# A change to a kernel

A Trainium2 kernel in raw Bass. Each change is traced through the code before it is run; then its result is given, and at the end why.

## The inputs

From the reference program:

~~~python
D_MODEL = 2048
BATCH = 1
SEQ = 256
DEPTH = 1
DEC_BATCH = 8
DEC_SEQ = 1
PAST_LEN = 2048
PAGE_SIZE = 128
EPS = 1e-6
MIX_WIDTH = D_MODEL
GLA_WIDTH = MIX_WIDTH // 2
GDN_WIDTH = MIX_WIDTH - GLA_WIDTH
GLA_HEADS = 4
GLA_DV = GLA_WIDTH // GLA_HEADS
GLA_DK = GLA_DV // 2
GLA_KW = GLA_HEADS * GLA_DK
GLA_GATE_RANK = 16
GLA_GATE_TEMP = 16.0
GDN_HEADS = 8
GDN_DV = GDN_WIDTH // GDN_HEADS
GDN_DK = GDN_DV
GDN_KW = GDN_HEADS * GDN_DK
GDN_VW = GDN_HEADS * GDN_DV
GDN_CONV_DIM = 2 * GDN_KW + GDN_VW
CONV_W = 4
CHUNK = 64
N_MEM = 256
XA_HEADS = 4
XA_HD = D_MODEL // XA_HEADS
D_FF = ((8 * D_MODEL + 767) // 768) * 256
IN_SIZES = (GLA_KW, GLA_KW, GLA_WIDTH, GLA_WIDTH, GLA_GATE_RANK, GDN_CONV_DIM, GDN_VW, GDN_HEADS, GDN_HEADS)
IN_COLS = sum(IN_SIZES)
kernel_name = "hybrid_gla_gdn_memory_decoder"
~~~

The reference program's inputs, by name, type and shape:

~~~text
x_prompt: float32 [1, 256, 2048]
x_sample: float32 [8, 1, 2048]
mem_prompt: float32 [1, 256, 2048]
cache_mem_k: float32 [1, 8, 256, 4, 512]
cache_mem_v: float32 [1, 8, 256, 4, 512]
state_gla: float32 [1, 8, 4, 128, 256]
state_gdn: float32 [1, 8, 8, 128, 128]
state_conv: float32 [1, 8, 3, 3072]
g_mix: float32 [1, 2048]
w_in: float32 [1, 2048, 7200]
gla_w_gate2: float32 [1, 16, 512]
gla_b_gate: float32 [1, 512]
gla_g_out: float32 [1, 256]
gdn_conv_w: float32 [1, 4, 3072]
gdn_a_log: float32 [1, 8]
gdn_dt_bias: float32 [1, 8]
gdn_g_out: float32 [1, 128]
w_out: float32 [1, 2048, 2048]
g_xattn: float32 [1, 2048]
g_mem: float32 [1, 2048]
xa_w_q: float32 [1, 2048, 2048]
xa_w_k: float32 [1, 2048, 2048]
xa_w_v: float32 [1, 2048, 2048]
xa_w_o: float32 [1, 2048, 2048]
g_ffn: float32 [1, 2048]
ffn_w_gate: float32 [1, 2048, 5632]
ffn_w_up: float32 [1, 2048, 5632]
ffn_w_down: float32 [1, 5632, 2048]
g_final: float32 [2048]
~~~

## The kernel

This version passes the check below. Parts that the changes do not touch are left out, as marked.

~~~python
from contextlib import ExitStack
import concourse.bass as bass
from concourse import mybir
F32 = mybir.dt.float32
R32 = mybir.dt.float32r
U32 = mybir.dt.uint32
ACT = mybir.ActivationFunctionType
ALU = mybir.AluOpType
AX_X = mybir.AxisListType.X
ds = bass.ds
P = 128
D = 2048
KT = D // P
T = 256
NB = 8
# ... lines 16 to 83 left out
def build(nc, a, o):
# ... lines 85 to 87 left out
    with ExitStack() as ctx:
# ... lines 89 to 93 left out
        def place(name, shape, dt, at=None):
            n = 4
            for d in shape[1:]:
                n *= d
            if at is None:
                at = Here.at
                Here.at += (n + 31) // 32 * 32
            return nc.alloc_sbuf_tensor_at(name, shape, dt, offset=at)
# ... lines 102 to 107 left out
        LEVELS0 = Here.at
# ... lines 109 to 123 left out
        w_hi = [place(f"w_hi{b}", [P, KT, P], R32) for b in range(2)]
        w_lo = [place(f"w_lo{b}", [P, KT, P], R32) for b in range(2)]
        A0 = Here.at
        act_hi = place("act_hi", [P, KT, TT], R32)
        act_lo = place("act_lo", [P, KT, TT], R32)
        M0 = Here.at
        cv = place("cv", [P, CT, TT], F32)
        gla = place("gla", [P, 32, TT], F32)
        S0 = Here.at
        strip = place("strip", [P, TT], F32)
        tail = place("tail", [P, 11, CT], F32)
        PRE0 = Here.at
        pre = place("pre", [P, 2, CW - 1 + TT], F32)
        G0 = Here.at
        cst = place("cst", [P, CT, 3 * NB], F32)
        cacc = place("cacc", [P, 2, TT], F32)
        B0 = Here.at
        xrows = place("xrows", [P, NC, D], F32, M0)
        xsrow = place("xsrow", [NB, D], F32, M0 + 16384)
        gmix = place("gmix", [KT, P], F32, M0 + 24576)
        grows = place("grows", [87 - KT, P], F32, M0 + 40960)
        cwrows = place("cwrows", [CW * CT, P], F32, M0 + 41472)
        crows = place("crows", [3 * NB, CT * P], F32, M0 + 28672)
        xsq = place("xsq", [P, 4, TT], F32, M0 + 43008)
        UNIT = 16 * P * 4
        gE = [place(f"gE{b}", [P, GH, T], F32, X0 + 4096 + 4096 * b) for b in range(2)]
        gst = place("gst", [P, NB, GH, GDV], F32, C0 + UNIT)
        A1 = C0 + UNIT + 32768
        gq = [place(f"gq{b}", [P, GH, T], F32, B0 + 8192 * b) for b in range(2)]
        gk = [place(f"gk{b}", [P, GH, T], F32, B0 + 8192 * b + 4096) for b in range(2)]
        gb = place("gb", [P, GH, T], F32, X0)
        gsc = place("gsc", [P, GH * NC, P], F32, X0 + 12288)
        gkd = place("gkd", [P, GH, T], F32, B0)
        gkdt = place("gkdt", [P, GH * NC, P], F32, B0 + 8192)
        gqd = place("gqd", [P, GH, P], F32, B0 + 4096)
        gs1 = place("gs1", [P, GH, GDV], F32, B0)
        gsf = place("gsf", [P, GH, GDV], F32, B0 + 12288)
        gz = place("gz", [P, GH, TT], F32, X0 + 4096)
        gaz = place("gaz", [P, GH, TT], F32, X0 + 8320)
        w2 = place("w2", [RANK, GH * GDK], F32, X0 + 12544)
        tails = place("tails", [4 * CT, 3, P], F32, PRE0)
        gvt = place("gvt", [P, NC, GH * GDV], F32, X0 + 4096)
        gvrow = place("gvrow", [NB, GH * GDV], F32, A1)
        ges = place("ges", [P, GH, NB], F32, CONVW0)
        gqe = place("gqe", [P, GH * NB, GH * NB], F32, C0)
        grow = place("grow", [P, GDV], F32, C0 + 4096)
        gkq = place("gkq", [P, GH, NB], F32, G0 + 256)
        gks = place("gks", [P, GH, NB], F32, CONVW0 + 128)
        gel = place("gel", [P, GH, 1], F32, G0 + 512)
        got = place("got", [P, 8, NB], F32, G0 + 544)
        U = place("U", [P, 16, P], F32, C0 + 2 * UNIT)
        LtD = place("LtD", [P, 16, 64], F32, C0)
        T64 = place("T64", [P, 16, 64], F32, C0)
        Tp = place("Tp", [P, 16, BLOCK], F32, C0 + 6144)
        Yd = place("Yd", [P, 16, 64], F32, C0 + 3 * UNIT)
        Z64 = place("Z64", [P, 16, 64], F32, C0 + 3 * UNIT)
        Yp = place("Yp", [P, 16, BLOCK], F32, C0 + 3 * UNIT + 4096)
        Up = place("Up", [P, 16, BLOCK], F32, C0 + 3 * UNIT + 6144)
        low = place("low", [P, P], F32, LEVELS0)
        packed = place("packed", [P, 6, BLOCK], F32, LEVELS0 + 6 * 4 * P)
        strip_of = place("strip_of", [P, 4], F32, LEVELS0 + 6 * 4 * P + 6 * 4 * BLOCK)
        parity = place("parity", [P, 2], F32, LEVELS0 + 6 * 4 * P + 6 * 4 * BLOCK + 32)
        Lt = place("Lt", [P, 16, P], F32, C0 + 4 * UNIT)
        QK = place("QK", [P, 16, P], F32, C0 + 5 * UNIT)
        ktok = place("ktok", [P, 16, P], F32, C0 + 6 * UNIT)
        vb = place("vb", [P, 16, P], F32, C0 + 7 * UNIT)
        rlen = place("rlen", [P, 16, TT], F32, B0 - 8 * TT)
        bst = place("bst", [P, NB, HB, P], F32, RAW0)
        EG = place("EG", [P, HB, P], F32, B0)
        kbg = place("kbg", [P, HB, P], F32, B0 + 4096)
        nw = place("nw", [P, HB, P], F32, B0 + 8192)
        bs1 = place("bs1", [P, HB, P], F32, B0 + 12288)
        uu = place("uu", [P, 16, P], F32, S0)
        bsf = place("bsf", [P, HB, P], F32, B0)
        urow = place("urow", [HB * NB, P], F32, B0 + 4096)
        sbc = place("sbc", [P, 320], F32, C0 + UNIT + 5120)
        sdiag = place("sdiag", [NB, 2, NB, HB], F32, C0 + 8 * UNIT)
        skq = place("skq", [P, NB, HB], F32, C0 + 8 * UNIT + 512)
        su = place("su", [P, NB, HB], F32, C0 + 8 * UNIT)
        gdk0 = place("gdk0", [P, 2, NB * HB], F32, C0 + 8 * UNIT + 256)
        gdk = place("gdk", [P, 2, NB * HB], F32, M0 + 83456 + 64)
        so = place("so", [P, NB, HB], F32, C0 + UNIT + 7168)
        skq2 = place("skq2", [P, NB, HB], F32, C0 + UNIT + 7680)
        srow = place("srow", [P, P], F32, B0 + 6144)
        sqk = cv[:, 16:24, 0:T]
        nsq = gla[:, 8:16, :]
        osq = cv[:, 8:16, :]
        TILE = 4 * TT
        oa_hi = place("oa_hi", [P, KT // 2, TT], R32, M0 + 32 * TILE)
        oa_lo = place("oa_lo", [P, KT // 2, TT], R32, M0 + 24 * TILE)
        ob_hi = place("ob_hi", [P, KT // 2, TT], R32, M0 + 8 * TILE)
        ob_lo = place("ob_lo", [P, KT // 2, TT], R32, M0 + 16 * TILE)
        ow_hi = place("ow_hi", [P, KT, TT], R32, M0)
        ow_lo = place("ow_lo", [P, KT, TT], R32, M0 + 4 * KT * TT)
        Q0 = M0 + 8 * KT * TT
        q = place("q", [P, KT, TT], F32, Q0)
        kT = place("kT", [P, KT, NM], F32, Q0 + 4 * KT * TT)
        vm = place("vm", [P, 2, D], F32, Q0 + 4 * KT * (TT + NM))
        mrows = place("mrows", [P, 2, D], F32, Q0 + 4 * KT * (TT + NM))
        R1 = Q0 + 4 * KT * (TT + NM) + 8 * D
        pick_row = place("pick_row", [P, NB], R32, R1)
        q_hi = place("q_hi", [P, XH, 4, 2, NB], R32, SSQ0)
        q_both = place("q_both", [P, XH, 4, 2, NB], F32, SSQ0)
        q_rows = place("q_rows", [P, 2, XD], R32, LEVELS0)
        mt = [kT[:, 14 + b, :].rearrange("p (c d) -> p c d", c=2) for b in range(2)]
        early = [kT[:, 4 * b:4 * b + 4, :].rearrange("p (m k) n -> p m (k n)", m=2) for b in range(EARLY)]
        ring = [place(f"ring{b}", [P, 2, XD], F32, A0 + 4096 * b) for b in range(RING)]
        pr = place("pr", [P, XH, KT // XH * TT], F32, Q0)
        prT = place("prT", [P, XH, KT // XH * NM], F32, Q0 + 4 * KT * TT)
        sc_s = sq[:, 0, 0:2 * NB * XH].rearrange("p (m n) -> p m n", m=2)
        p_s = sq[0:NB * XH, 1, 0:NM]
        spread = place("spread", [P, 2, XH, NB * NB], F32, LEVELS0)
        orow = place("orow", [P, XD], F32, Q0 + 4 * KT * TT + 4 * (KT // XH * NM - XD))
        ff_hi = place("ff_hi", [P, HALF_K, TT], R32, M0)
        ff_lo = place("ff_lo", [P, HALF_K, TT], R32, M0 + 4 * HALF_K * TT)
        F0 = M0 + 8 * HALF_K * TT
        g_s = place("g_s", [P, 2, TT], F32, F0)
        u_s = place("u_s", [P, 2, TT], F32, F0 + 8 * TT)
        f_s = place("f_s", [P, 2, TT], F32, F0 + 16 * TT)
        yT = place("yT", [P, 4, TT], F32, A0)
        yrows = place("yrows", [P, NC, D], F32, F0 + 24 * TT)
        ysrow = place("ysrow", [NB, D], F32, A0 + 17408)
        piece = place("piece", [P, 1024], F32, F0 + 24 * TT + 8 * D)
        piece_row = place("piece_row", [P, 1024], F32, F0 + 24 * TT + 8 * D + 4096)
        x_keep = nc.dram_tensor("x_keep", [P, KT * TT], F32, kind="Internal").ap()
        new_rows = nc.dram_tensor("new_rows", [2 * NB, 1024], F32, kind="Internal").ap()
        ps = ctx.enter_context(nc.psum_tensor("ps", [P, 8, 512], F32))
        W4 = 4
        raw_landed = [[sem(f"raw_landed{b}{m}") for m in range(2)] for b in range(2)]
        hi_split = sem("hi_split")
        lo_split = sem("lo_split")
        units_done = sem("units_done")
        acc_free = sem("acc_free")
        rows_landed = sem("rows_landed")
        crows_landed = sem("crows_landed")
        xrows_landed = sem("xrows_landed")
        mrows_landed = sem("mrows_landed")
        second_half_landed = sem("second_half_landed")
        gmix_landed = sem("gmix_landed")
        consts_ready = sem("consts_ready")
        cols_turned = sem("cols_turned")
        cols_ready = sem("cols_ready")
        x_turned = sem("x_turned")
        x_ready = sem("x_ready")
        x_split = sem("x_split")
        pool_order = sem("pool_order")
        sq_ready = sem("sq_ready")
        ssq_zero = sem("ssq_zero")
        m_taken = sem("m_taken")
        x_taken = sem("x_taken")
        kv_out = sem("kv_out")
        scalars_landed = sem("scalars_landed")
        tails_out = sem("tails_out")
        ff_split = sem("ff_split")
        dve_credit = sem("dve_credit")
        ring_landed = [sem(f"ring_landed{b}") for b in range(RING)]
        q_halved = sem("q_halved")
        q_turned = sem("q_turned")
        q_kept = sem("q_kept")
        k_turned = sem("k_turned")
        mt_ready = sem("mt_ready")
        columns_ready = sem("columns_ready")
        gla_done = sem("gla_done")
        srow_done = sem("srow_done")
        gla_gated = sem("gla_gated")
        o_gated = sem("o_gated")
        o_hi = sem("o_hi")
        sx_copied = sem("sx_copied")
        rows_copied = sem("rows_copied")
# ... lines 293 to 487 left out
        for name in ("turned scalars prep gla_pre gla_exp gla_lvl gla_scored gla_picked gla_turned "
# ... lines 489 to 491 left out
                     "gdn_kbg gdn_f gdn_e gdn_out half_hi half_lo half_done o_mixed bst_landed gdn_sx gdn_sbc gdn_sval "
                     "gdn_ub gdn_u norm_sq norm_sum norm_rb silu_g o_ready tails_copied "
# ... lines 494 to 497 left out
        def W(eng, name, n):
            eng.wait_ge(N[name], n)
# ... lines 500 to 597 left out
        def _(sp):
# ... lines 599 to 642 left out
            sp.wait_ge(srow_done, 1)
# ... lines 644 to 828 left out
        def _(pe):
# ... lines 830 to 1009 left out
            def on_state(step):
                m = step // 4
                for h in (2 * (step % 4), 2 * (step % 4) + 1):
                    for j in range(NB // 2):
                        mm = pe.matmul(ps[32 * j:32 * j + 32, 1, 0:P], sqk[:, 2 * j + m, 32 * h:32 * h + 32],
                                       bst[:, 2 * j + m, h, :], start=m == 0 and h == 0, stop=m == 1 and h == HB - 1)
                if step == NB - 1:
                    mm.then_inc(srow_done, 1)
            def norm_sum(t):
                pe.matmul(ps[:, NORM_BANK[t], 0:TT], ones[:, :], nsq[:, 2 * t, :], start=True, stop=False)
                pe.matmul(ps[:, NORM_BANK[t], 0:TT], ones[:, :], nsq[:, 2 * t + 1, :], start=False, stop=True)\
                  .then_inc(N["norm_sum"], 1)
# ... lines 1022 to 1038 left out
            pe.wait_ge(rows_copied, 1)
            for e in range(2):
                mm = turn(ps[:, 5, 256 + e * P:256 + (e + 1) * P], grow[:, e * P:(e + 1) * P])
            mm.then_inc(N["gla_turned"], 1)
            def sample_rows():
                pe.wait_ge(rows_copied, 2)
                turn(ps[:, 1, 192:320], srow[:, :])
                W(pe, "gdn_sx", 1)
                for m in range(2):
                    pe.matmul(ps[:, 1, m * 64:(m + 1) * 64], ones[0:NB, :],
                              sdiag[:, m, :, :].rearrange("p b h -> p (b h)"), start=True, stop=True)
                pe.matmul(ps[:, 1, 2 * 64:3 * 64], ones[:, :], skq[:, :, :].rearrange("p b h -> p (b h)"),
                          start=True, stop=True).then_inc(N["gdn_sbc"], 1)
            def first_product(half):
                for i in range(4):
                    at = block_of(i)
                    mm = pe.matmul(ps[at, HALF_BANK[half], 0:8 * BLOCK], ident[at, at], Lt[at, 8 * half:8 * half + 8, at],
                                   start=True, stop=True)
                mm.then_inc(N["tyuy_done"], 1)
            def left_product(l, half):
                W(pe, "inv_ready", ready(l - 1, half))
                if l == 2:
                    W(pe, "y_copied", picked(1, half))
                for n in range(8):
                    v = 8 * half + n
                    for p in range(2):
                        at = rows_of(p)
                        mm = pe.matmul(ps[at, HALF_BANK[half], n * BLOCK:(n + 1) * BLOCK], LtD[at, v, :], Tp[at, v, :],
                                       start=True, stop=True)
                mm.then_inc(N["y_done"], 1)
            def right_product(l, half):
                W(pe, "y_copied", picked(l, half))
                for n in range(8):
                    v = 8 * half + n
                    for p in range(2):
                        at = rows_of(p)
                        mm = pe.matmul(ps[at, HALF_BANK[half], n * BLOCK:(n + 1) * BLOCK], Yd[at, v, :], Up[at, v, :],
                                       start=True, stop=True)
                mm.then_inc(N["tyuy_done"], 1)
            def left_of_blocks(half):
                W(pe, "inv_ready", ready(SQUARE_LEVELS, half))
                for n in range(8):
                    v = 8 * half + n
                    for i in (0, 2):
                        mm = pe.matmul(block_ps(i + 1, half, n), Lt[block_of(i), v, block_of(i + 1)], Tp[block_of(i), v, :],
                                       start=True, stop=True)
                mm.then_inc(N["y_done"], 1)
            def right_of_blocks(half):
                W(pe, "y_copied", picked(SQUARE_LEVELS + 1, half))
                for n in range(8):
                    v = 8 * half + n
                    pe.matmul(block_ps(1, half, n), Up[block_of(1), v, :], Yp[block_of(1), v, :], start=True, stop=True)
                    for i in (0, 2):
                        mm = pe.matmul(block_ps(i, half, n), Yp[block_of(i + 1), v, :], Up[block_of(i + 1), v, :],
                                       start=True, stop=True)
                mm.then_inc(N["tyuy_done"], 1)
            def left_of_halves(half):
                W(pe, "inv_ready", ready(SQUARE_LEVELS + 1, half))
                W(pe, "u_spread", 3 * half + 2)
                for n in range(8):
                    v = 8 * half + n
                    mm = pe.matmul(ps[64:P, HALF_BANK[half], 64 * n:64 * n + 64], Lt[0:64, v, 64:P], T64[0:64, v, :],
                                   start=True, stop=True)
                mm.then_inc(N["y_done"], 1)
            def right_of_halves(half):
                W(pe, "y_copied", picked(LEVELS - 1, half))
                W(pe, "u_spread", 3 * half + 3)
                for n in range(8):
                    v = 8 * half + n
                    mm = pe.matmul(ps[0:64, HALF_BANK[half], 64 * n:64 * n + 64], Z64[64:P, v, :], U[64:P, v, 64:P],
                                   start=True, stop=True)
                mm.then_inc(N["tyuy_done"], 1)
            def first_outputs(g):
                W(pe, "inv_ready", ready(LEVELS - 1, g))
                for n in range(4):
                    h = 4 * g + n
                    pe.matmul(unit_ps(g, n), kbg[:, h, :], U[:, 2 * h + 1, :], start=True, stop=True)
                    mm = pe.matmul(unit_ps(2 + g, n), U[:, 2 * h, :], vb[:, 2 * h, :], start=True, stop=True)
                mm.then_inc(N["gdn_f"], 1)
            W(pe, "gdn_lt", 1)
# ... lines 1119 to 1131 stand in the diff
            norm_sum(1)
            left_product(2, 0)
            norm_sum(2)
# ... lines 1135 to 1161 stand in the diff
                W(pe, "gdn_kbg", 2 + g)
                for n in range(4):
                    h = 4 * g + n
                    pe.matmul(unit_ps(4 + g, n), ktok[:, 2 * h, :], uu[:, 2 * h, :], start=True, stop=True)
                    mm = pe.matmul(unit_ps(6 + g, n), uu[:, 2 * h, :], QK[:, 2 * h, :], start=True, stop=True)
                mm.then_inc(N["gdn_f"], 1)
            for g in range(2):
                W(pe, "gdn_e", g + 3)
                for n in range(4):
                    h = 4 * g + n
                    pe.matmul(unit_ps(g, n), U[:, 2 * h + 1, :], vb[:, 2 * h + 1, :], start=True, stop=False)
                    mm = pe.matmul(unit_ps(g, n), nw[:, h, :], bs1[:, h, :], start=False, stop=True)
                mm.then_inc(N["gdn_f"], 1)
            W(pe, "gdn_sval", 1)
            turn(ps[0:NB * HB, 2, 0:P], su[:, :, :].rearrange("p b h -> p (b h)")).then_inc(N["gdn_u"], 1)
            for g in range(2):
                W(pe, "gdn_e", g + 5)
                for n in range(4):
                    h = 4 * g + n
                    pe.matmul(unit_ps(4 + g, n), bs1[:, h, :], cv[:, h, P:T], start=True, stop=False)
                    pe.matmul(unit_ps(4 + g, n), uu[:, 2 * h + 1, :], QK[:, 2 * h + 1, :], start=False, stop=True)
                    mm = pe.matmul(unit_ps(6 + g, n), ktok[:, 2 * h + 1, :], uu[:, 2 * h + 1, :], start=True, stop=True)
                mm.then_inc(N["gdn_f"], 1)
            def head_sums(g):
                ph = PH["w_out"]
                W(pe, "norm_sq", g + 2)
                banks = (acc(ph, 2), acc(ph, 3)) if g == 0 else (4, 5)
                for t in range(4):
                    mm = pe.matmul(ps[:, banks[t // 2], (t % 2) * T:(t % 2 + 1) * T], ones[:, :], osq[:, 4 * g + t, 0:T],
                                   start=True, stop=True)
                if g == 1:
                    mm = pe.matmul(ps[:, 6, 0:64], ones[:, :], osq[:, :, T:TT], start=True, stop=True)
                mm.then_inc(N["norm_sum"], 1)
            W(pe, "o_ready", 2)
            W(pe, "gdn_ub", 1)
            head_sums(0)
            half_products(pe, 0, 0, 0, 4)
            head_sums(1)
            half_products(pe, 0, 0, 4, 8)
            W(pe, "norm_rb", GH + 1 + 1)
            half_products(pe, 2, 0)
            half_products(pe, 1, 0)
            half_products(pe, 3, 0)
            W(pe, "o_ready", 4)
            for u in range(4):
                half_products(pe, u, 1)
            with pe.Fori(1, PH["w_out"].loops) as i:
                for u in range(4):
                    out_products(pe, i, u)
            pe.wait_ge(acc_free, PH["x_q"].t0 + ACC_CREDIT)
            def first_even(h):
                p = KEYS_AT[QUERY_AT[h]][0] if h else 0
                return p + p % 2
            def turn_query(h):
                pe.wait_ge(q_halved, h + 1 + 1)
                if h:
                    W(pe, "s_dot", first_even(h) - 2 + 1 + 2)
                for d in range(4):
                    mm = turn(ps[0:2 * NB, 6, d * P:(d + 1) * P], q_both[:, h, d, :, :].rearrange("p m b -> p (m b)"))
                mm.then_inc(q_turned, 1)
            def spread_query(n):
                W(pe, "s_dot", n + 1)
                for h in range(XH):
                    if n == first_even(h):
                        pe.wait_ge(q_kept, h + 1)
                h, b = n // NB, n % NB
                mm = pe.matmul(ps[:, 6 + n % 2, :], pick_row[:, b:b + 1].broadcast_to([P, P]), q_rows[:, h % 2, :],
                               start=True, stop=True)
                mm.then_inc(N["s_qb"], 1)
            def turn_keys(g):
                rows_wait(pe, 0, g)
                if g:
                    W(pe, "att_pT", g)
                pe.wait_ge(k_kept, 2 * g + 2)
                for d in range(4):
                    for c in range(2):
                        mm = turn(ps[:, 4 + d // 2, (d % 2) * NM + c * P:(d % 2) * NM + (c + 1) * P],
                                  vm[:, c, g * XD + d * P:g * XD + (d + 1) * P])
                mm.then_inc(k_turned, 1)
            def scores(h):
# ... lines 1242 to 1322 left out
            for j in range(KT):
                if j == 4:
                    pe.wait_ge(rows_copied, 3)
# ... lines 1326 to 1406 left out
        def _(act):
# ... lines 1408 to 1457 left out
            def run_with_pieces(half, take, nxt):
                ph = PH[f"gu{half}"]
                def step(i, u, store, more):
# ... lines 1461 to 1466 left out
                for u in range(4):
                    step(0, u, False, True)
                with act.Fori(1, NB) as i:
                    for u in range(4):
                        step(i, u, True, True)
                for u in range(4):
                    step(NB, u, True, False)
                for i in range(NB + 1, ph.loops - 1):
                    for u in range(4):
                        step(i, u, False, False)
# ... lines 1477 to 1587 left out
                act.activation(gkdt[:, 4 * m:4 * m + 4, :], heads_of(4 + m), ACT.Copy).then_inc(N["gla_tok"], 1)
            for m in range(2):
                act.activation(gvt[:, 0, m * 512:(m + 1) * 512], ps[:, 6 + m, :], ACT.Copy).then_inc(N["gla_tok"], 1)
            W(act, "gla_turned", 2)
            for m in range(2):
                act.activation(gvt[:, 1, m * 512:(m + 1) * 512], ps[:, 2 + m, :], ACT.Copy).then_inc(N["gla_tok"], 1)
            W(act, "gla_turned", 3)
            for m in range(2):
                act.activation(gvrow[:, m * 512:(m + 1) * 512], ps[0:NB, 6 + m, :], ACT.Copy).then_inc(N["gla_tok"], 1)
            W(act, "gla_mm", 1)
            for m in range(2):
                ins = act.activation(gs1[:, 2 * m:2 * m + 2, :], ps[:, m, :].rearrange("p (h v) -> p h v", h=2), ACT.Copy)
            ins.then_inc(N["gla_s"], 1)
            act.wait_ge(acc_free, PH["w_out"].t0 + ACC_CREDIT)
            for m in range(2):
                v = gla[:, 16 + 8 * m:24 + 8 * m, :]
                act.activation(v, v, ACT.Silu).then_inc(N["silu_g"], 1)
            def keys_taken(g):
                W(act, "gdn_turned", g + 1)
                act.activation(ktok[:, 4 * g:4 * g + 4, :], heads_of(TURN_BANK[g]), ACT.Copy).then_inc(N["gdn_ktok"], 1)
            keys_taken(0)
            W(act, "silu_g", 2)
            for e in range(2):
                v = gla[:, 16 + e:24:2, :]
                act.activation(v, v, ACT.Copy, scale=cols[:, GAIN_GLA + e:GAIN_GLA + e + 1]).then_inc(N["silu_g"], 1)
            for g in range(1, 4):
                keys_taken(g)
            v = gla[:, 24:32, :]
            act.activation(v, v, ACT.Copy, scale=cols[:, GAIN_GDN:GAIN_GDN + 1]).then_inc(N["silu_g"], 1)
            def rows_taken():
                W(act, "gla_smm", 2)
                act.activation(grow[:, :], ps[:, 5, 0:GDV], ACT.Copy).then_inc(rows_copied, 1)
            def decay_exps(g):
                W(act, "gdn_dmin", g + 1)
                W(act, "gdn_pair", g + 1)
                act.activation(EG[:, 2 * g:2 * g + 2, :],
                               ps[:, 4 * (g % 2), :].rearrange("p (h c t) -> p h c t", h=2, c=2)[:, :, 1, :], ACT.Exp)
                act.activation(QK[:, 4 * g:4 * g + 4, :], QK[:, 4 * g:4 * g + 4, :], ACT.Exp).then_inc(N["gdn_dexp"], 1)
            rstd_gla = nsq[:, 1:8:2, :]
            def log_taken(t):
                W(act, "norm_sum", t + 1)
                act.activation(nsq[:, 2 * t + 1, :], ps[:, NORM_BANK[t], 0:TT], ACT.Ln, bias=consts[:, 0:1], scale=1.0 / GDV)\
                   .then_inc(N["norm_rb"], 1)
            def by_parity(dst, half):
                for e in range(2):
                    ins = act.activation(dst[:, 8 * half:8 * half + 8, block_of(e)], packed_ps(half), ACT.Copy,
                                         scale=parity[:, e:e + 1])
                ins.then_inc(N["y_copied"], 1)
            def factor_kept(half):
                W(act, "inv_ready", ready(0, half))
                by_parity(LtD, half)
            def left_kept(l, half):
                W(act, "y_done", lefts(l, half))
                if l <= SQUARE_LEVELS:
                    by_parity(Yd, half)
                elif l == SQUARE_LEVELS + 1:
                    act.activation(Yp[:, 8 * half:8 * half + 8, :], packed_ps(half), ACT.Copy).then_inc(N["y_copied"], 1)
                else:
                    act.activation(Z64[64:P, 8 * half:8 * half + 8, :],
                                   ps[64:P, HALF_BANK[half], :].rearrange("p (u t) -> p u t", u=8), ACT.Copy)\
                       .then_inc(N["y_copied"], 1)
            def spread(dst, src, half, strips):
                for b in strips:
                    ins = act.activation(dst[:, 8 * half:8 * half + 8, block_of(b)], src[:, 8 * half:8 * half + 8, :], ACT.Copy,
                                         scale=strip_of[:, b:b + 1])
                ins.then_inc(N["u_spread"], 1)
            def small_spread(half):
                W(act, "inv_ready", ready(SQUARE_LEVELS, half))
                spread(U, Up, half, (1, 3))
            def rest_spread(half):
                act.activation(T64[0:BLOCK, 8 * half:8 * half + 8, 0:BLOCK], Tp[0:BLOCK, 8 * half:8 * half + 8, :], ACT.Copy)
                act.activation(T64[0:64, 8 * half:8 * half + 8, BLOCK:64], Tp[0:64, 8 * half:8 * half + 8, :], ACT.Copy,
                               scale=strip_of[0:64, 1:2]).then_inc(N["u_spread"], 1)
                spread(U, Up, half, (0, 2))
            decay_exps(0)
            rows_taken()
            decay_exps(1)
            act.wait_ge(gla_done, 1)
            act.activation(nsq, gla[:, 0:8, :], ACT.Square).then_inc(N["norm_sq"], 1)
            decay_exps(2)
# ... lines 1668 to 1696 stand in the diff
                act.wait_ge(gla_gated, 2 * m + 2)
                act.activation(oa_hi[:, 4 * m:4 * m + 4, :], gla[:, 16 + 4 * m:20 + 4 * m, :], ACT.Copy).then_inc(o_hi, 1)
            for g in range(2):
                W(act, "gdn_f", g + 1)
                act.activation(nw[:, 4 * g:4 * g + 4, :], heads_of(g), ACT.Copy, scale=-1.0)
                act.activation(uu[:, 8 * g:8 * g + 8:2, :], heads_of(2 + g), ACT.Copy).then_inc(N["gdn_e"], 1)
            gated_hi(0)
            for g in range(2):
                W(act, "gdn_f", g + 3)
                act.activation(bs1[:, 4 * g:4 * g + 4, :], heads_of(4 + g), ACT.Copy)
                act.activation(cv[:, 4 * g:4 * g + 4, 0:P], heads_of(6 + g), ACT.Copy).then_inc(N["gdn_e"], 1)
            gated_hi(1)
            W(act, "gdn_sval", 1)
            half_split_hi(act, 0, 0)
            for g in range(2):
                W(act, "gdn_f", g + 5)
                act.activation(uu[:, 8 * g + 1:8 * g + 8:2, :], heads_of(g), ACT.Copy).then_inc(N["gdn_e"], 1)
            W(act, "gdn_u", 1)
            act.activation(urow[:, :], ps[0:NB * HB, 2, 0:P], ACT.Copy).then_inc(N["gdn_ub"], 1)
            for u in HALF_ORDER[1:]:
                half_split_hi(act, u, 0)
            for g in range(2):
                W(act, "gdn_out", 2 * g + 1)
                act.activation(osq[:, 4 * g:4 * g + 4, :], cv[:, 4 * g:4 * g + 4, :], ACT.Square).then_inc(N["norm_sq"], 1)
            for g in range(2):
                W(act, "norm_sum", GH + g + 1)
                banks = (acc(PH["w_out"], 2), acc(PH["w_out"], 3)) if g == 0 else (4, 5)
                for t in range(2):
                    ins = act.activation(osq[:, 4 * g + 2 * t:4 * g + 2 * t + 2, 0:T],
                                         ps[:, banks[t], :].rearrange("p (h t) -> p h t", h=2), ACT.Ln,
                                         bias=consts[:, 0:1], scale=1.0 / P)
                if g == 1:
                    ins = act.activation(osq[:, :, T:TT], ps[:, 6, 0:64].rearrange("p (h b) -> p h b", h=8),
                                         ACT.Ln, bias=consts[:, 0:1], scale=1.0 / P)
                ins.then_inc(N["norm_rb"], 1)
            W(act, "norm_rb", GH + 1 + 2)
            for g in range(2):
                act.activation(osq[:, 4 * g:4 * g + 4, :], osq[:, 4 * g:4 * g + 4, :], ACT.Exp, scale=-0.5)\
                   .then_inc(N["norm_rb"], 1)
            half_split_hi(act, 0, 1)
            for g in range(2):
                act.wait_ge(o_gated, g + 1)
                act.activation(ob_hi[:, 4 * g:4 * g + 4, :], gla[:, 24 + 4 * g:28 + 4 * g, :], ACT.Copy).then_inc(o_hi, 1)
            for u in range(1, 4):
                half_split_hi(act, u, 1)
            ph = PH["w_out"]
            split(ph, 1, 0)
            split(ph, 1, 1)
            with act.Fori(1, ph.loops - 1) as i:
                for u in range(4):
                    split(ph, i, u + 2) if u < 2 else split(ph, i + 1, u - 2)
            i = ph.loops - 1
            for u in range(4):
                split(ph, i, u + 2) if u < 2 else split(PH["x_q"], 0, u - 2)
            def memory_rstd():
                act.wait_ge(mrows_landed, 16)
                for c in range(NC):
                    act_link(act, act.activation(q[:, 8:16, 0:T], mrows[:, c, :].rearrange("p (k t) -> p k t", k=8),
                                                 ACT.Square, accum_out=small[:, MSUM, c:c + 1]))
                act_link(act, act.activation(small[:, MRSTD, 0:2], small[:, MSUM, 0:2], ACT.Ln, scale=1.0 / D,
                                             bias=consts[:, 0:1]))
                act_link(act, act.activation(small[:, MRSTD, 0:2], small[:, MRSTD, 0:2], ACT.Exp, scale=-0.5))
            def keep_rows(g, v):
                if v:
                    W(act, "k_out", 16 * (g + 1))
                ph = PH["mem_v" if v else "mem_k"]
                act.wait_ge(units_done, ph.u0 + 4 * g + 4 + UNIT_CREDIT)
                for c in range(2):
                    act.activation(vm[:, c, g * XD:(g + 1) * XD], ps[:, (ph.t0 + 2 * g + c) % 4, :], ACT.Copy,
                                   scale=small[:, MRSTD, c:c + 1]).then_inc(acc_free, 1)
            def keep_columns(g):
                act.wait_ge(k_turned, g + 1)
                if g == 0:
                    W(act, "s_dot", EARLY_PIECES + 2)
                for m in range(2):
                    act.activation(flat(kT[:, 4 * g + 2 * m:4 * g + 2 * m + 2, :]), ps[:, 4 + m, :], ACT.Copy).then_inc(k_kept, 1)
            def exponentials(h):
                W(act, "att_max", h + 1)
                for c in range(NC):
                    ins = act.activation(pr[:, h, c * NM:(c + 1) * NM], ps[:, 4, c * NM:(c + 1) * NM], ACT.Exp, scale=SCALE,
# ... lines 1777 to 1779 left out
            for n in range(3 * KT):
# ... lines 1781 to 1806 left out
                if n == 3 * KT - 1:
                    W(act, "s_o", NB)
                    act.activation(orow[:, :], ps[:, 6, :], ACT.Copy).then_inc(rows_copied, 1)
# ... lines 1810 to 1865 left out
        def _(dve):
# ... lines 1867 to 2203 left out
            def sample_outputs():
                dve.wait_ge(sx_copied, 1)
                decay, beta, dots = sbc[:, 0:64], sbc[:, 64:128], sbc[:, 128:192]
                dve.tensor_copy(gdk0[:, 0, :], decay)
                dve.tensor_copy(gdk0[:, 1, :].rearrange("p (b h) -> p b h", h=HB), on_samples(cv[:, 8:16, T:TT]))
                prod = sbc[:, 192:320].rearrange("p (n s) -> p s n", s=2)
# ... lines 2210 to 2453 left out
~~~

## The check

Each version is built for the chip and then run in the instruction-level simulator with its race detector on. The run must end, and the outputs must be finite and agree with the reference within bounds. A version can fail by a data race, a semaphore race, a deadlock, NaN or inf, wrong values, a read of memory that it has not written, or a refusal by the build. The simulator fills memory that was never written with NaN and refuses most reads of bytes that still belong to an earlier tile.

## Change 1, to the kernel above

~~~diff
--- before.py
+++ after.py
@@ -1119,13 +1119,12 @@
             pairs(2)
             pe.wait_ge(columns_ready, 2)
             pe.wait_ge(N["bst_landed"], 16)
-            for step in range(4):
+            for step in range(3):
                 on_state(step)
             W(pe, "gdn_lt", 2)
             pairs(3)
             first_product(0)
-            for step in range(4, NB):
-                on_state(step)
+            on_state(3)
             W(pe, "norm_sq", 1)
             W(pe, "gdn_lt", 3)
             norm_sum(0)
@@ -1135,27 +1134,31 @@
             right_product(2, 0)
             W(pe, "gdn_lt", 4)
             first_product(1)
+            norm_sum(3)
             for l in range(3, SQUARE_LEVELS + 1):
                 left_product(l, 0)
                 left_product(l - 1, 1)
                 right_product(l, 0)
                 right_product(l - 1, 1)
             left_of_blocks(0)
-            sample_rows()
-            norm_sum(3)
+            on_state(4)
+            on_state(5)
             left_product(SQUARE_LEVELS, 1)
             right_of_blocks(0)
             right_product(SQUARE_LEVELS, 1)
+            on_state(6)
             left_of_halves(0)
+            on_state(7)
             left_of_blocks(1)
             right_of_halves(0)
             right_of_blocks(1)
             W(pe, "gdn_kbg", 1)
-            pe.wait_ge(sx_copied, 1)
             W(pe, "norm_rb", GH)
             first_outputs(0)
             left_of_halves(1)
+            sample_rows()
             right_of_halves(1)
+            pe.wait_ge(sx_copied, 1)
             first_outputs(1)
             for g in range(2):
                 W(pe, "gdn_e", g + 1)
@@ -1668,29 +1671,30 @@
             factor_kept(0)
             decay_exps(3)
             left_kept(2, 0)
-            act.wait_ge(srow_done, 1)
-            act.activation(srow[:, :], ps[:, 1, 0:P], ACT.Copy).then_inc(rows_copied, 1)
             log_taken(0)
+            factor_kept(1)
             log_taken(1)
-            factor_kept(1)
             log_taken(2)
             for l in range(3, SQUARE_LEVELS + 1):
                 left_kept(l, 0)
                 left_kept(l - 1, 1)
+                if l == 3:
+                    log_taken(3)
             small_spread(0)
             left_kept(SQUARE_LEVELS + 1, 0)
-            W(act, "gdn_sbc", 1)
-            act.activation(sbc[:, :], ps[:, 1, 0:320], ACT.Copy).then_inc(sx_copied, 1)
-            log_taken(3)
             left_kept(SQUARE_LEVELS, 1)
             rest_spread(0)
             small_spread(1)
             left_kept(LEVELS - 1, 0)
             left_kept(SQUARE_LEVELS + 1, 1)
             rest_spread(1)
+            act.wait_ge(srow_done, 1)
+            act.activation(srow[:, :], ps[:, 1, 0:P], ACT.Copy).then_inc(rows_copied, 1)
             W(act, "norm_rb", GH)
             act.activation(rstd_gla, rstd_gla, ACT.Exp, scale=-0.5).then_inc(N["norm_rb"], 1)
             left_kept(LEVELS - 1, 1)
+            W(act, "gdn_sbc", 1)
+            act.activation(sbc[:, :], ps[:, 1, 0:320], ACT.Copy).then_inc(sx_copied, 1)
             W(act, "norm_rb", GH + 1)
             act.wait_ge(N["state_out"], 16)
             def gated_hi(m):
~~~

### Trace

1. The diff, in order:
   - PE: steps 0-2 of `on_state` run before `pairs(3)` and step 3 after `first_product(0)`. Steps 4-7 move into the inverse levels. All write PSUM bank 1, columns 0:128, and read `bst` and `sqk`.
   - PE: `norm_sum(3)` moves up behind `first_product(1)`.
   - PE: `sample_rows()` moves from behind `left_of_blocks(0)` to behind `left_of_halves(1)`. The `sx_copied` wait moves behind `right_of_halves(1)`.
   - ACT: the `srow` copy moves behind `rest_spread(1)` and the `sbc` copy behind `left_kept(LEVELS - 1, 1)`. `log_taken(3)` moves into the trip l == 3, and `factor_kept(1)` moves ahead of `log_taken(1)`.

2. Is the state group intact? Steps 0..7 still run in order. At h=0, step 0 (m=0) starts all four 32-row strips, and step 7 (m=1, h=7) stops them and raises `srow_done` to 1. An interleaved writer in bank 1 would clear bits, since a start clears a whole bank per quadrant by the Trainium skill's PSUM page. `HALF_BANK` is left out, but steps 4-7 already ran after `first_product(0)`, and `sample_rows` ran amid both halves with its bank 1 result still pending, so neither half uses bank 1.

3. Does `norm_sum(3)` meet a pending reader? Previously it sat between `sample_rows()` and the `sx_copied` wait, so its bank is not bank 1. At its new place `right_product(2, 0)` has waited for `left_kept(2, 0)`, which follows `decay_exps(3)` on ACT's FIFO queue, and `gdn_lt` is 4. Reuse of `NORM_BANK[3]` cannot be checked because the table is left out. `log_taken(3)` needs `norm_sum` 4, issued before the l loop, so that wait can be met.

4. Do PE and ACT wait on each other? ACT reaches `srow_done` after `left_kept(SQUARE_LEVELS + 1, 1)`, which needs `left_of_blocks(1)`. PE issues that after `on_state(7)`, so it closes. `left_of_halves(1)` wants `u_spread` 5, and `rest_spread(1)` gives 5 and 6 before the `srow` wait. `sample_rows` wants `rows_copied` 2, which is `rows_taken` plus `srow`. ACT's next `left_kept(LEVELS - 1, 1)` needs `y_done` from `left_of_halves(1)`, issued ahead of `sample_rows`. ACT then waits `gdn_sbc`. These two queues alone have no cycle.

5. Bank 1 again: `first_outputs(0)` writes units 0 and 2, read back as `heads_of(0)` and `heads_of(2)`. `first_outputs(1)` writes units 1 and 3 and now sits behind `sx_copied`. Bank 1 is kept until the `sbc` copy.

6. `bst` lives at RAW0. SP holds at `sp.wait_ge(srow_done, 1)`, which still follows the last state read, so later raw loads are delayed but ordered.

7. The bytes of `srow`: `place("srow", [P, P], F32, B0 + 6144)` covers B0+6144 to B0+6656. `kbg` is `[P, HB, P]` at B0+4096. `on_state` uses h up to 7 = HB-1, so HB is 8 and `kbg` covers B0+4096 to B0+8192. Head 4 begins at 4096 + 4*512 = 6144. So `srow` is exactly `kbg[:, 4, :]`.

8. Which came first before the change? PE ran `sample_rows()`, the last reader of `srow`, and only later `W(pe, "gdn_kbg", 1)`. As far as the printed lines show, `kbg` could be written afterwards. Now PE passes `W(pe, "gdn_kbg", 1)` and issues `first_outputs(0)` before it reads `srow`. Only that one `gdn_kbg` wait precedes both `first_outputs`, and the second reads `kbg[:, 4..7, :]`, so count 1 apparently covers head 4 as well.

9. What keeps ACT's `srow` write away from `kbg`? The wait in front of the copy is `srow_done` alone, a PE signal. The writer's lines are left out. If its order after the `srow` read came from inverse progress (`tyuy_done` following `sample_rows` in PE order), that order is gone: the `kbg` write and ACT's `srow` write have no edge, and `kbg` head 4 or `srow` is spoiled. If it waits directly on `gdn_sbc` or `sx_copied`, PE stops at `gdn_kbg` 1 before `sample_rows` can supply them, a deadlock. PE's own `sx_copied` wait beside the `gdn_kbg` wait suggests that `gdn_kbg` did not imply it.

10. `sbc` at C0+13312 to C0+14592 overlaps neither `Tp` (ending at C0+8192) nor `U` (from C0+16384). `sample_outputs` waits `sx_copied`, but its place in DVE's order is left out.

11. The shared bytes of `srow` and `kbg[:, 4, :]` decide. Either the writes are unordered or the single `gdn_kbg` wait closes a cycle. An unordered write is the likelier form, reported by the race detector before values are compared. Deadlock is second.

Verdict before the run: it fails with a data race (chance of passing: 10 in 100).

### Result

The version read memory that it had not written, or went out of bounds.

~~~text
RuntimeError: Attempt to read data for sbuf tensor kbg_130 (id: 87) accessed memory that's potentially conflicting with
  - srow_144 (line 101, 
~~~

## Trying a fix

Steps 7 to 9 found this fault: the cut message sets `kbg_130` against `srow_144`, and `srow` at B0 + 6144 is head 4 of `kbg`. The late ACT copy lands on it. A repair must supply separate bytes; `nw`'s head 0 is written only after `gdn_sbc`.

~~~diff
--- before.py
+++ after.py
@@ -205,5 +205,5 @@
         so = place("so", [P, NB, HB], F32, C0 + UNIT + 7168)
         skq2 = place("skq2", [P, NB, HB], F32, C0 + UNIT + 7680)
-        srow = place("srow", [P, P], F32, B0 + 6144)
+        srow = place("srow", [P, P], F32, B0 + 8192)
         sqk = cv[:, 16:24, 0:T]
         nsq = gla[:, 8:16, :]
~~~

`srow` now covers B0 + 8192 to B0 + 8704, past the end of `kbg`. The earlier PE reads of `gkdt` precede `srow_done`, and ACT overwrites the bytes with `nw` only after waiting for `gdn_sbc`, raised after the `srow` read. No space is added. The remaining risks are a left-out access to those bytes, and a second ordering fault in `norm_sum(3)` or the DVE code that the refused read hid. The printed order favours passing. Chance of passing: 80 in 100.

The patched version passed the check.

The pass confirms that bytes apart from `kbg` suffice in the simulator; the patched version was not run on a chip. It cures the fault with no added wait and keeps every move of the change. The try's "Steps 7 to 9 found this fault" goes too far: step 9 looks for a missing edge, but ACT's copy is ordered before `first_outputs(1)`. Nor must a repair supply separate bytes to pass the check: the kernel before the change had the two tensors on the same bytes, and passed. The new bytes also lie in `gkdt`, `gq[1]` and head 0 of `nw`. The PE reads of `gkdt` and the uses of `gq[1]` are left out, so that they come before the copy, and that no other left-out line uses the bytes meanwhile, rests on the run alone.

## Why change 1 failed

The rule is the check's own: most reads of bytes that another tensor has since taken, read as the old one, are refused.

PE now runs `first_outputs(0)`, `left_of_halves(1)`, `sample_rows()`, `right_of_halves(1)`, `first_outputs(1)`. `sample_rows()` starts with `pe.wait_ge(rows_copied, 2)`, raised by ACT's copy into `srow`. That write therefore always completes before `first_outputs(1)` reads `kbg[:, h, :]` with h = 4. That this head was the one refused is likely, from the arithmetic.

Before the change, `srow` was read for the last time before `W(pe, "gdn_kbg", 1)`, and `sx_copied` was awaited before either `first_outputs`. The bytes were written as `srow` first, then as `kbg`.

A chip, not run, would be harmed if that was the read refused: `first_outputs(1)` would take the sample rows for head 4 of `kbg`.

The trace in hindsight. Steps 7 and 8 found the shared bytes and that `first_outputs(1)` reads `kbg[:, 4..7, :]`. Step 9 then went wrong: "What keeps ACT's `srow` write away from `kbg`?" was asked only about the writer of `kbg`, with a race or a deadlock as the two outcomes. Step 11 repeated this: "Either the writes are unordered or the single `gdn_kbg` wait closes a cycle." The reader was not followed.

The overwrite and the read are ordered, in the wrong direction, so no missing edge is needed. With step 8's inference that `gdn_kbg` 1 covers head 4, both tensors are written before `sample_rows()` reads `srow`, so whichever was written first is lost. The deadlock branch assumed waits that no printed line shows, and the patched version ran to its end with every wait of the change in place.

The steps that decide and hold are 7 and 8.

To carry over. When a write and its reads move later in a kernel with hand-placed overlapping tensors, list every later reader of the overlapped bytes, here per head. A semaphore that orders the new write before such a read does not protect it, unless the reader's own data is written again in between.
